# A change to a kernel

A Trainium2 kernel in raw Bass. Each change is traced through the code before it is run; then its result is given, and at the end why.

## The inputs

From the reference program:

~~~python
D_MODEL = 1024
BATCH = 1
SEQ = 512
DEPTH = 1
CHUNK = 64
Q_BLOCK = 128
EPS = 1e-6
POOL_WIDTH = D_MODEL // 4
POOL_WINDOWS = (2, 4, 8, 16)
POOL_GROUPS = len(POOL_WINDOWS)
POOL_GROUP = POOL_WIDTH // POOL_GROUPS
GLA_WIDTH = D_MODEL // 4
GLA_HEADS = 4
GLA_HEAD_DIM = GLA_WIDTH // GLA_HEADS
GLA_GATE_RANK = 16
GLA_TAU = 16.0
FOX_WIDTH = D_MODEL - POOL_WIDTH - GLA_WIDTH
FOX_HEAD_DIM = 64
FOX_HEADS = FOX_WIDTH // FOX_HEAD_DIM
D_FF = ((-(-8 * D_MODEL // 3)) + 255) // 256 * 256
IN_SIZES = (POOL_WIDTH,
            GLA_WIDTH, GLA_WIDTH, GLA_WIDTH, GLA_WIDTH,
            GLA_GATE_RANK,
            FOX_WIDTH, FOX_WIDTH, FOX_WIDTH,
            FOX_HEADS)
IN_WIDTH = sum(IN_SIZES)
MLA_HEADS = 8
MLA_NOPE = 64
MLA_ROPE = 32
MLA_V = 64
MLA_Q_RANK = 384
MLA_KV_RANK = 256
ROPE_BASE = 10000.0
MLA_WIDTH = MLA_HEADS * MLA_V
DSA_HEADS = 8
DSA_HEAD_DIM = 64
DSA_WIDTH = DSA_HEADS * DSA_HEAD_DIM
IDX_HEADS = 8
IDX_DIM = 32
TOPK_MAX = 256
REL_BUCKETS = 32
def setup_inputs(seed=0):
    out = dict(first_inputs(seed))
    for name, value in second_inputs(seed + 1).items():
        if name != "x":
            out[name + "_2"] = value
    return out
def setup_inputs(seed=0):
    import zlib
    import numpy as np
    out = dict(_drawn_inputs(seed))
    spreads = {}
    factors = {'ln1': 3.177,
     'b_a': 3.667,
     'gla_gn': 7.651,
     'ln2': 3.874,
     'norm_g_2': 4.293,
     'g_q_lat_2': 8.0,
     'g_kv_lat_2': 8.0}
    for name, (base, spread) in spreads.items():
        noise = np.random.default_rng([zlib.crc32(name.encode()), seed]).standard_normal(out[name].shape)
        drawn = base * np.exp(spread * noise) if base else spread * noise
        out[name] = __import__('jax').numpy.asarray(drawn.astype(out[name].dtype))
    for name, factor in factors.items():
        out[name] = (out[name] * factor).astype(out[name].dtype)
    return out
~~~

## The kernel

This version passes the check below. Parts that the changes do not touch are left out, as marked.

~~~python
from contextlib import ExitStack
import numpy as np
import concourse.bass as bass
from concourse import mybir
from concourse.alu_op_type import AluOpType as ALU
F32 = mybir.dt.float32
F32R = mybir.dt.float32r
BF16 = mybir.dt.bfloat16
ACT = mybir.ActivationFunctionType
AX = mybir.AxisListType.X
D = 1024
T = 512
# ... lines 13 to 41 left out
    def tick(self, *names):
        self.n += self.by
        for name in names:
            self.value[name] = self.n
        return self.sem, self.by
# ... lines 47 to 53 left out
    def wait_ge(self, *points):
        if self.counting:
            return
        need = {}
        for point in points:
            if point is None:
                continue
            signal, name = point
            value = signal.total if name is None else signal.value[name]
            if value > max(self.passed.get(id(signal), 0), need.get(id(signal), (0, 0))[1]):
                need[id(signal)] = signal, value
        for key, (signal, value) in need.items():
            self.passed[key] = value
            self.e.wait_ge(signal.sem, value)
# ... lines 68 to 73 left out
class Ring:
    def __init__(self, bufs):
        self.bufs, self.free, self.n = bufs, [None] * len(bufs), 0
    def ready(self, count=1):
        return all(self.free[(self.n + i) % len(self.bufs)] != "taken" for i in range(count))
    def take(self):
        i = self.n % len(self.bufs)
        self.n += 1
        free = self.free[i]
        assert free != "taken", "a buffer is taken before it was released"
        self.free[i] = "taken"
        return i, self.bufs[i], free
    def give(self, i, point):
        self.free[i] = point
# ... lines 88 to 109 left out
def f32(ap):
    return ap.bitcast(F32)
def turned_at(hl, kb):
    return 128 + 640 * kb if hl == 0 else 1920 - 768 * kb
def strided(t, first, step, n):
    a = t[:, first:first + 128]
    return bass.AP(tensor=a.tensor, offset=a.offset, ap=[a.ap[0], [step, n], [1, 128]])
def build(nc, wall, xT, vecs, wa, wp, relb, cf, cph, coh, cb, scratch, outT):
    plan = []
    ctx = ExitStack()
    with ctx:
        KB = 1024
        place = {"at": 16896}
        def at(name, shape, dt, off):
            return nc.alloc_sbuf_tensor_at(name, shape, dt, offset=off)
        def fixed(name, shape, dt=F32):
            size = int(np.prod(shape[1:])) * (2 if dt == BF16 else 4)
            t = at(name, shape, dt, place["at"])
            place["at"] += (size + 31) // 32 * 32
            return t
        X = fixed("X", [128, NK, T])
        HH = fixed("HH", [128, NK, T], F32R)
        HL = fixed("HL", [128, NK, T], F32R)
# ... lines 133 to 146 stand in the diff
        Rf_at = place["at"]
        Rf = fixed("Rf", [128, T])
        rtok = fixed("rtok", [128, 24])
        acc0 = fixed("acc0", [128, T])
        acc1_at = place["at"]
        acc = [acc0, fixed("acc1", [128, T])]
        sq_at = [place["at"], place["at"] + 4 * T]
        sqb = [fixed("sq0", [128, T]), fixed("sq1", [128, T])]
        tmp_at = place["at"]
        tmpb = [fixed("tmp0", [128, T]), fixed("tmp1", [128, T])]
        tmp_r = [at(f"tmp{i}_r", [128, T], F32R, tmp_at + 4 * T * i) for i in range(2)]
        small = fixed("small", [128, 32])
        wi = fixed("wi", [128, 4, 8])
        m8 = fixed("m8", [128, 8])
        sel = fixed("sel", [128, 8])
        w_sm = at("w_sm", [128, NK, 32], F32, acc1_at + KB)
        rbs = fixed("rbs", [32, 8])
        wa_sb = at("wa_sb", [128, 256], F32, Rf_at)
        wp_sb = at("wp_sb", [128, 2, 128], F32, Rf_at + KB)
        gmask = at("gmask", [128, 128], F32, acc1_at)
        gones = at("gones", [128, 128], F32, acc1_at + 512)
        R = (place["at"] + 511) // 512 * 512
        assert R + 94 * KB <= 229368, R + 94 * KB - 229368
        def sub(name, shape, dt, off):
            return at(name, shape, dt, R + int(off * KB))
        MH = sub("MH", [128, 8, T], F32R, 0)
        ML = sub("ML", [128, 8, T], F32R, 16)
        g_bc = [sub("g_bc", [128, T], F32, 8), sub("g_b2", [128, T], F32, 30)]
        g_e = [sub("g_e", [128, T], F32, 10), sub("g_e2", [128, T], F32, 26)]
        g_qi = sub("g_qi", [128, T], F32, 12)
        g_ki = sub("g_ki", [128, T], F32, 14)
        g_qe = [sub("g_qe", [128, T], F32, 72), sub("g_qe2", [128, T], F32, 24)]
        g_kh = sub("g_kh", [128, T], F32, 74)
        g_kt = sub("g_kt", [128, 4, 128], F32, 28)
        g_q = sub("g_q", [128, 2, T], F32, 32)
        g_k = sub("g_k", [128, 2, T], F32, 36)
        g_g = sub("g_g", [128, 2, T], F32, 40)
        g_v = sub("g_v", [128, 4, 256], F32, 44)
        f_st = [sub(f"f_st{i}", [128, 2, T], F32, o) for i, o in enumerate((84, 8, 32, 40))]
        f_v = sub("f_v", [128, 4, T], F32, 56)
        f_s1 = [[sub(f"f_s1{i}{hl}", [128, T], F32R, o) for hl, o in enumerate(os)] for i, os in
                enumerate(((36, 38), (44, 46)))]
        f_m1 = [[sub(f"f_m1{i}{hl}", [128, T], F32R, o) for hl, o in enumerate(os)] for i, os in
                enumerate(((76, 78), (80, 82)))]
        f_s2 = [[sub(f"f_s2{i}{hl}", [128, T], F32R, o) for hl, o in enumerate(os)] for i, os in
# ... lines 192 to 197 stand in the diff
        fw1 = sub("fw1", [128, T], F32, 4)
        fw2 = sub("fw2", [128, T], F32, 6)
        fw3 = sub("fw3", [128, T], F32, 92)
        parts = [sub(f"part{j}", [128, T], F32R, 16 + 2 * j) for j in range(3)]
        PT = sub("PT", [128, 2560], F32, 84)
        g_S = sub("g_S", [128, 8, 128], F32, 76)
        g_at = sub("g_at", [128, 2, 4, 128], F32, 80)
        icnt = sub("icnt", [128, 2, T], F32, 84)
        rset = sub("rset", [128, T], F32, 88)
        p_u = sub("p_u", [128, 2, 16 + T], F32, 48)
        p_a = [sub(f"p_a{i}", [128, 2, 16 + T], F32, 52.25 + 4.25 * i) for i in range(2)]
        smz = sub("smz", [128, T], F32, 90)
        GH = sub("GH", [128, FH, T], F32R, 0)
        GL = sub("GL", [128, FH, T], F32R, 22)
        fg = [sub(f"fg{i}", [128, T], F32, 44 + 2 * i) for i in range(3)]
        fs = [sub(f"fs{i}", [128, T], F32, 50 + 2 * i) for i in range(3)]
        fa = [sub(f"fa{i}", [128, T], F32, 56 + 2 * i) for i in range(3)]
        i_q = sub("i_q", [128, 2, T], F32, 0)
        i_s = sub("i_s", [128, T], F32, 4)
# ... lines 217 to 228 left out
        sq0, sq1 = (at(f"sq{i}_late", [128, T], F32R, o) for i, o in enumerate(sq_at))
# ... lines 230 to 239 left out
        a_k = [sub(f"a_k{i}", [128, T], F32, 54 + 4 * i) for i in range(4)]
        a_v = sub("a_v", [128, 4, T], F32, 68)
        a_half = [sub(f"a_h{i}", [128, T], F32, o) for i, o in enumerate((8, 10, 4, 6, 68, 70, 72, 74))]
        YBH = sub("YBH", [128, 4, T], F32R, 52)
        YBL = sub("YBL", [128, 4, T], F32R, 60)
        zb = [sub(f"zb{i}", [128, T], F32, 76 + 2 * i) for i in range(2)]
        Pc = [sub(f"Pc{i}", [128, T], F32, o) for i, o in enumerate((80, 82, 0))]
        g_late = [sub(f"g_late{i}", [128, T], F32, 80 + 2 * i) for i in range(4)]
        RQ = sub("RQ", [128, T], F32, 42)
        RK = sub("RK", [128, T], F32, 50)
        oh = sub("oh", [32, REL], F32, 36)
        brow = sub("brow", [8, REL], F32, 39)
        MGH = sub("MGH", [128, 8, T], F32R, 0)
        MGL = sub("MGL", [128, 8, T], F32R, 16)
        rows = nc.dram_tensor("rows", (8, REL), F32, kind="Internal").ap()
        bank = [ctx.enter_context(nc.psum_tensor(f"bank{i}", [128, 512], F32)) for i in range(8)]
        signals = []
        def signal(name, by=1):
            signals.append(Signal(ctx.enter_context(nc.semaphore(name)), by))
            return signals[-1]
# ... lines 260 to 265 stand in the diff
        keys_in = signal("keys_in", 16)
        copies_out = [signal(f"copies_out{h}", 16) for h in range(8)]
        bias_in = [signal(f"bias_in{i}", 16) for i in range(2)]
        y_out, y_out_a = signal("y_out", 16), signal("y_out_a", 16)
        w_first = signal("w_first", 16)
        w_hi, w_low_v, w_low_g = signal("w_hi"), signal("w_low_v"), signal("w_low_g")
        fill = signal("fill")
        hi, low = signal("hi"), signal("low")
        square, square_v, total_v, total_g = signal("square"), signal("square_v"), signal("total_v"), signal("total_g")
        dense, sums = signal("dense"), signal("sums")
        norm_a, norm_v = signal("norm_a"), signal("norm_v")
        out_v, out_a = signal("out_v"), signal("out_a")
        tanh, silu = signal("tanh"), signal("silu")
        forget_p, forget_a, forget_v = signal("forget_p"), signal("forget_a"), signal("forget_v")
        stack_a, stack_v = signal("stack_a"), signal("stack_v")
        bstack_a, bstack_v = signal("bstack_a"), signal("bstack_v")
        bstack_in = [signal(f"bstack_in{i}", 16) for i in range(3)]
        gla_p, gla_a, gla_v = signal("gla_p"), signal("gla_a"), signal("gla_v")
        pool_p, pool_a, pool_v, pool_g = signal("pool_p"), signal("pool_a"), signal("pool_v"), signal("pool_g")
        logits, turned, mixed = signal("logits"), signal("turned"), signal("mixed")
# ... lines 286 to 394 left out
        def norm(name, a, ready, r, n, at_eps=0, halves=None):
            i, b = column_sums(name, a, ready, halves)
            do("norm", name=name, r=r, n=n, b=b, bias=eps[:, at_eps:at_eps + 1])
            t_ring.give(i, norm_a(name + " ln"))
        def token_norm(name, of, r, at_c):
            i, t, free = tmp_ring.take()
            do("token_norm", name=name, of=of, r=r, at_c=at_c, t=t, free=free)
# ... lines 402 to 427 left out
        scaled("sm", smz[:, :], 1.0, norm=norm_a("n1"))(sm_b)
        s_ring.give(sm_i, out_v("sm"))
        for (name, _, dst, scale), b in zip(firsts, early):
            scaled(name, dst, scale, norm=norm_a("n1"))(b)
        do("ranks")
        d_ring.free = [out_v("pu0"), out_v("pu1")]
        y_ring.free = [out_v("gk0"), None]
# ... lines 435 to 444 left out
        def gla_pair(hp):
# ... lines 446 to 458 left out
            for hl in range(2):
                do("gla_cut", hp=hp, hl=hl, b=taken[hl][1])
                s_ring.give(taken[hl][0], gla_v(("att", hp, hl)))
                if hl == 0:
                    do("gla_kh", hp=hp, t4=t4)
                    tmp_ring.give(i, gla_v(("kh", hp)))
# ... lines 465 to 513 left out
        n1 = norm_a("n1")
# ... lines 515 to 727 left out
        def ffn_norm(between):
            (m1, _, free1), (m2, _, free2) = tmp_ring.take(), tmp_ring.take()
            halves = tmp_r[m1], tmp_r[m2]
            do("sums_halves", name="n2", a=acc[0], ready=total_v(("n2", 7)), hi=halves[0], lo=halves[1], free1=free1,
# ... lines 732 to 785 left out
        n3 = norm_a("n3")
        do("rel_in")
        e_ring = Ring([bank[6], bank[7], bank[0], bank[1]])
        e_ring.free = y_ring.free + d_ring.free
# ... lines 790 to 807 left out
        y_ring.free, d_ring.free = e_ring.free[0:2], e_ring.free[2:4]
# ... lines 809 to 945 left out
        i, b, free = t_ring.take()
# ... lines 947 to 949 left out
        is_ring.free = [s_ring.free[0], y_ring.free[0], s_ring.free[1], y_ring.free[1]]
        relu_ring = Ring(i_t)
        relu_ring.free = [None, None, istack_v(("q", 0)), istack_v(("q", 1))]
        weave(index_scores(), side, 1.0)
        s_ring.free, y_ring.free = is_ring.free[0::2], is_ring.free[1::2]
# ... lines 955 to 957 left out
        pc_ring.free = [None, None, idx_v((1, 7))]
# ... lines 959 to 1142 left out
        def split_low(u):
            return unit_low[u](u)
        def sync_program(q):
            e = q.e
            loads = [1]
            def load(u):
                while loads[0] <= min(u, NU - 1):
                    n = loads[0]
                    loads[0] += 1
                    if n >= NST:
                        q.wait_ge(split_low(n - NST))
                    e.dma_start(WS[:, n % NST, :], wall[n]).then_inc(*w_in[n % NST].tick(n))
            for kind, s in steps:
                if kind == "start":
                    e.dma_start(V[:, :], vecs).then_inc(*vecs_in.tick())
                    e.dma_start(WS[:, 0, 0:512], wall[0, :, 0:512]).then_inc(*w_first.tick())
                    for c in range(1, NK):
                        e.dma_start(X[:, c, :], xT[:, c, :]).then_inc(*x_in[c].tick())
                        if c == 1:
# ... lines 1162 to 1169 stand in the diff
                        q.wait_ge(fill("ranks"))
                        e.dma_start(wa_sb[32 * g:32 * g + 16, :], wa).then_inc(*consts_in.tick())
                    e.dma_start(wp_sb[:, :, :], wp).then_inc(*consts_in.tick())
                    e.dma_start(icnt[:, :, :], cph[:, 0:1024].rearrange("p (a n) -> p a n", a=2)).then_inc(
                        *consts_in.tick())
                    e.dma_start(rset[:, :], cph[:, 1024:1536]).then_inc(*consts_in.tick())
                elif kind == "split" or kind == "split_first" and s["half"]:
                    load(s.get("u", 0) + s.get("ahead", NST))
                elif kind == "rows":
                    for j in range(3):
                        q.wait_ge(forget_v(("part", j)))
                        e.dma_start(f_rows[8 * j:8 * j + 8, :], f32(parts[j][fr, :])).then_inc(*rows_in.tick())
                elif kind == "stack_rows":
                    i = s["i"]
                    for hl in range(2):
                        hd, o = 2 * s["p"] + hl, 64 - 64 * hl
                        q.wait_ge(rows_in(), fill(("stack", i, hl)), s["free"])
                        e.dma_start(f32(f_s2[i][hl][o + 3:o + 6, :]), f_rows[hd:hd + 17:8, :]).then_inc(
                            *stack_in[i][hl].tick())
# ... lines 1189 to 1211 left out
                elif kind == "rel_in":
# ... lines 1213 to 1216 left out
                    e.dma_start(RT[:, :], cf[:, 128:640]).then_inc(*rope_in.tick())
# ... lines 1218 to 1253 left out
        def tensor_program(q):
# ... lines 1255 to 1260 left out
            for kind, s in steps:
                if kind == "start":
                    q.wait_ge(fill("ones"))
                    for _ in range(10):
                        e.matmul(bank[2][:, 0:128], ones[:, :], ones[:, :], start=True, stop=True)
# ... lines 1266 to 1278 left out
                elif kind == "mm_firsts":
                    k = s["k"]
                    for t, b in zip(s["tiles"], s["b"]):
                        q.wait_ge(hi(("h1", k)), w_hi("first" if t < 4 else t // UT))
# ... lines 1283 to 1303 left out
                    b, cs = s["b"], slice(s["tb"] * 128, s["tb"] * 128 + 128)
                    for t, k in s["tiles"]:
                        wh, wl = weights(t, 256)
                        q.wait_ge(s["free"] if k == 0 else None, split_low(t // UT), low((s["x"], k)))
                        e.matmul(b[:, 0:256], xh[:, k, cs], wh, start=k == 0, stop=False)
                        e.matmul(b[:, 0:256], xh[:, k, cs], wl, start=False, stop=False)
                        m = e.matmul(b[:, 0:256], xl[:, k, cs], wh, start=False, stop=k == NK - 1)
                        if k == NK - 1:
                            ends = unit_ends([t0 for t0, _ in s["every"]], 2) if s["tb"] == 3 else []
                            m.then_inc(*dense.tick((s["name"], s["tb"]), *ends))
                elif kind == "mm_av":
                    cs = slice(s["tb"] * 128, s["tb"] * 128 + 128)
                    for t, c2, k in s["tiles"]:
                        wh, wl = weights(t, 256)
                        b = s["b"][:, 256 * c2:256 * c2 + 256]
                        q.wait_ge(s["free"], split_low(t // UT), low(("lk", k)))
                        e.matmul(b, LKH[:, k, cs], wh, start=k == 0, stop=False)
                        e.matmul(b, LKH[:, k, cs], wl, start=False, stop=False)
                        m = e.matmul(b, LKL[:, k, cs], wh, start=False, stop=k == 1)
                    ends = unit_ends([t0 for t0, _, _ in s["tiles"]], 2) if s["tb"] == 3 else []
# ... lines 1324 to 1330 stand in the diff
                            *sums.tick(s["name"]))
                    else:
                        q.wait_ge(s["ready"], s["free"], fill("ones"))
                        e.matmul(s["b"][:, :], ones[:, :], s["a"][:, :], start=True, stop=True).then_inc(
                            *sums.tick(s["name"]))
                elif kind == "gla_gate":
                    hp = s["hp"]
                    q.wait_ge(out_v("sm"), consts_in(), s["free"])
# ... lines 1339 to 1345 stand in the diff
                    m.then_inc(*gla_p.tick(("kt", s["hp"])))
                elif kind == "gla_att":
                    q.wait_ge(gla_v(("ki", s["hp"])), *s["free"])
                    for n in range(8):
                        o = slice(64 * (n % 2), 64 * (n % 2) + 64)
                        for hl in range(2):
                            r = slice(64 * hl, 64 * hl + 64)
                            m = e.matmul(s["b"][hl][o, 64 * (n // 2):64 * (n // 2) + 64], g_ki[r, 64 * n:64 * n + 64],
                                         g_qi[r, 64 * n:64 * n + 64], start=True, stop=True)
                    m.then_inc(*gla_p.tick(("att", s["hp"])))
                elif kind == "gla_kv":
                    hp = s["hp"]
                    q.wait_ge(gla_a(("kt", hp)), out_a(("gv", 3)), *s["free"])
                    for n4 in range(4):
                        for par in range(2):
                            r = slice(64 * par, 64 * par + 64)
                            m = e.matmul(s["b"][par][:, n4 * 128:n4 * 128 + 128], g_kt[r, n4, :],
                                         g_v[r, n4, hp * 128:hp * 128 + 128], start=True, stop=True)
                    m.then_inc(*gla_p.tick(("kv", hp)))
# ... lines 1365 to 1374 left out
                        m = e.matmul(b[:, 64 * n:64 * n + 64], g_S[:, n, :], g_qe[hp][:, 64 * n:64 * n + 64],
                                     start=False, stop=n == 7)
                    m.then_inc(*gla_p.tick(("y", hp)))
                elif kind == "gla_norm":
                    hp = s["hp"]
                    q.wait_ge(gla_a(("square", hp)), s["free_b2"])
                    e.matmul(s["b2"][:, :], gones[:, :], s["sq"][:, :], start=True, stop=True).then_inc(
                        *gla_p.tick(("sum", hp)))
                elif kind == "pool_out":
                    j = s["j"]
                    q.wait_ge(pool_v("end"), s["free"], consts_in())
                    e.matmul(s["b"][:, :], wp_sb[:, j, :], p_d[:, j, :], start=True, stop=True).then_inc(
                        *pool_p.tick(j))
                elif kind in ("logits_fox", "logits_mla", "logits_dsa"):
                    b, i, hl, u = s["b"], s["i"], s["hl"], s["u"]
                    n, hd = 128 * (i + 1), u[1]
                    qs = slice(i * 128, i * 128 + 128)
                    if kind == "logits_fox":
                        at_i = s["qk"]
# ... lines 1394 to 1411 stand in the diff
                    q.wait_ge(share(s["u"])(s["u"]), s["free"])
                    for kb in range(i + 1):
                        at_b = (kb if s["hl"] == 0 else i - kb) * 128
                        m = e.transpose(s["b"][:, at_b:at_b + 128], s["p"][:, kb * 128:kb * 128 + 128], ident[:, :])
                    m.then_inc(*turned.tick(s["u"]))
                elif kind == "mix":
                    a, p, b = s["a"], s["p_no"], s["b"]
                    v, v_in = {"fox": (f_v, f"fv{p // 2}"), "mla": (a_v, "av"), "dsa": (b_v, f"bv{p // 2}")}[a]
                    q.wait_ge(moved(s["u"]), out_a((v_in, 3)), s["free"])
                    for kb in range(4):
                        for hl in range(2):
                            at_pt, hd = turned_at(hl, kb), 2 * p + hl
                            m = e.matmul(b[64 * hl:64 * hl + 64, 128 * kb:512], v[:, kb, hd * 64:hd * 64 + 64],
                                         s["pt"][:, at_pt + 128 * kb:at_pt + 512], start=kb == 0, stop=kb == 3)
                    m.then_inc(*mixed.tick(s["u"]))
                elif kind == "bias_row":
                    c = s["c"]
                    q.wait_ge(rel_in(), s["free"])
                    e.matmul(s["b"][0:8, 0:320], rbs[:, :], oh[:, 320 * c:320 * c + 320], start=True,
                             stop=True).then_inc(*row_p.tick(c))
                elif kind == "index_weights":
                    q.wait_ge(out_v("is"), s["free"])
                    for tb in range(4):
                        m = e.transpose(s["b"][:, 8 * tb:8 * tb + 8], i_s[32:40, tb * 128:tb * 128 + 128],
                                        ident[32:40, 32:40])
# ... lines 1437 to 1456 left out
                elif kind == "last_sums":
                    q.wait_ge(total_v(("n4", 6)), *s["free"])
                    for h in range(2):
                        e.matmul(s["b"][h][:, 0:256], ones[:, :], acc[0][:, halves[h]], start=True, stop=False)
                elif kind == "last_sum":
                    q.wait_ge(last_a(("square", s["h"])))
                    e.matmul(s["b"][:, 0:256], ones[:, :], s["sq"][:, 0:256], start=False, stop=True).then_inc(
                        *sums.tick(("n4", s["h"])))
        def scalar_program(q):
            e = q.e
            for kind, s in steps:
# ... lines 1468 to 1478 left out
                elif kind == "halve_x":
                    c = s["c"]
                    q.wait_ge(x_in[c](), vecs_in())
                    e.activation(HH[:, c, :], X[:, c, :], ACT.Copy, scale=vec("ln1", c)).then_inc(*hi.tick(("h1", c)))
# ... lines 1483 to 1486 left out
                elif kind == "sums_halves":
                    q.wait_ge(s["ready"], s["free1"])
                    e.activation(s["hi"][:, :], s["a"][:, :], ACT.Copy).then_inc(*norm_a.tick(s["name"] + " hi"))
                elif kind == "norm":
                    name, r = s["name"], s["r"]
                    q.wait_ge(sums(name), fill("eps"), out_v(("up", 2 * FH - 1)) if name == "n3" else None)
                    e.activation(r[:, :], s["b"][:, :], ACT.Ln, scale=1.0 / s["n"], bias=s["bias"]).then_inc(
                        *norm_a.tick(name + " ln"))
                    q.wait_ge(norm_a(name + " ln"))
                    e.activation(r[:, :], r[:, :], ACT.Exp, scale=-0.5).then_inc(*norm_a.tick(name))
# ... lines 1497 to 1540 left out
                elif kind == "gla_qe":
                    q.wait_ge(gla_v(("last", s["hp"])))
                    e.activation(s["t4"][:, :], s["t4"][:, :], ACT.Exp, scale=1.0 / 16).then_inc(
                        *gla_a.tick(("kh", s["hp"])))
# ... lines 1545 to 1559 left out
                elif kind == "gla_out":
                    hp = s["hp"]
                    q.wait_ge(gla_v(("out", hp)), rows_in())
                    e.activation(MH[:, 2 + hp, :], g_q[:, hp, :], ACT.Copy).then_inc(*hi.tick(("mix", 2 + hp)))
                elif kind == "pool_out":
# ... lines 1565 to 1569 left out
                    e.activation(MH[:, j, :], s["t1"][:, :], ACT.Copy).then_inc(*hi.tick(("mix", j)))
# ... lines 1571 to 1589 left out
                elif kind == "take_y":
                    p, t1 = s["p_no"], s["t1"]
                    if s["a"] == "fox":
                        q.wait_ge(mixed(s["u"]), stack_v(("k", 3)))
                        e.activation(MH[:, 4 + p, :], s["y"][:, :], ACT.Copy).then_inc(*hi.tick(("mix", 4 + p)))
                    elif s["a"] == "mla":
                        q.wait_ge(gated_v(s["u"]), row_out())
                        e.activation(YAH[:, p, :], t1[:, :], ACT.Copy).then_inc(*hi.tick(("ya", p)))
                    else:
                        q.wait_ge(gated_v(s["u"]))
                        e.activation(YBH[:, p, :], t1[:, :], ACT.Copy).then_inc(*hi.tick(("yb", p)))
                elif kind == "halve_next":
# ... lines 1602 to 1605 left out
                    e.activation(HH[:, m, :], X[:, m, :], ACT.Copy, scale=scale).then_inc(*hi.tick((s["what"], m)))
# ... lines 1607 to 1610 left out
                elif kind == "ffn_up":
                    j, jj = s["j"], s["jj"]
                    q.wait_ge(gate_up(jj), dense(("down", 7, 0)) if s["half"] else None)
                    e.activation(GH[:, j, :], fa[jj % 3][:, :], ACT.Copy).then_inc(*hi.tick((f"gu{s['half']}", j)))
# ... lines 1615 to 1642 left out
                elif kind == "latent_high":
                    c, x = s["c"], s["x"]
                    q.wait_ge(out_v(s["name"]))
                    e.activation(HALVES[x][0][:, c, :], s["t"][:, :], ACT.Copy,
                                 scale=vec("g_kv_lat_2" if x == "lk" else "g_q_lat_2", c)).then_inc(*hi.tick((x, c)))
# ... lines 1648 to 1650 left out
                elif kind == "merge":
                    m = s["m"]
                    q.wait_ge(merge(m))
                    e.activation(MGH[:, m, :], s["q"][:, :], ACT.Copy, scale=0.5).then_inc(*hi.tick(("mg", m)))
# ... lines 1655 to 1670 left out
                elif kind == "last_sum":
                    h, r = s["h"], Rb[:, halves[s["h"]]]
                    q.wait_ge(sums(("n4", h)))
                    e.activation(r, s["b"][:, 0:256], ACT.Ln, scale=1.0 / D, bias=eps[:, 0:1]).then_inc(
                        *norm_a.tick(("n4 ln", h)))
                    q.wait_ge(norm_a(("n4 ln", h)))
                    e.activation(s["b"][:, 256:512], r, ACT.Exp, scale=-0.5).then_inc(*norm_a.tick(("n4", h)))
                    q.wait_ge(norm_a(("n4", h)))
                    e.activation(r, r, ACT.Exp, scale=-0.5).then_inc(*norm_a.tick(("n4 copy", h)))
        def vector_program(q):
            e = q.e
            for kind, s in steps:
# ... lines 1683 to 1695 left out
                    q.wait_ge(w_hi(0 if s["half"] else "first"))
                    e.tensor_tensor(WL[:, 0, cs], WS[:, 0, cs], f32(WH[:, 0, cs]), ALU.subtract).then_inc(
                        *w_low_v.tick(0 if s["half"] else "first"))
                elif kind == "halve_x":
                    c = s["c"]
                    q.wait_ge(hi(("h1", c)))
                    e.scalar_tensor_tensor(HL[:, c, :], X[:, c, :], vec("ln1", c), f32(HH[:, c, :]), ALU.mult,
                                           ALU.subtract).then_inc(*low.tick(("h1", c)))
                elif kind == "square" and s["line"] is total_v:
                    a, (what, m) = acc[0], s["key"]
                    q.wait_ge(square(s["key"]))
                    if m == 0:
                        e.tensor_copy(a[:, :], s["s"][:, :]).then_inc(*total_v.tick(s["key"]))
                    else:
                        q.wait_ge(total_v((what, m - 1)))
                        e.tensor_tensor(a[:, :], a[:, :], s["s"][:, :], ALU.add).then_inc(*total_v.tick(s["key"]))
                elif kind == "sums_halves":
                    q.wait_ge(norm_a(s["name"] + " hi"), s["free2"])
                    e.tensor_tensor(s["lo"][:, :], s["a"][:, :], f32(s["hi"][:, :]), ALU.subtract).then_inc(
# ... lines 1715 to 1721 stand in the diff
                                               op0=ALU.mult, op1=ALU.add, accum_out=rtok[:, c0 + tb:c0 + tb + 1]).then_inc(
                            *norm_v.tick(s["name"] if tb == 3 else (s["name"], tb)))
                elif kind == "square_wide":
                    m = s["m"]
                    q.wait_ge(out_v(("down", m, 1)), norm_v("wide"), s["free"])
                    e.scalar_tensor_tensor(s["s"][:, :], X[:, m, :], rtok[:, 16 + m:17 + m], X[:, m, :], ALU.mult,
                                           ALU.mult).then_inc(*square_v.tick(m))
                elif kind == "scaled":
                    q.wait_ge(dense(s["name"]), s["norm"], *(s["free"] or []))
                    e.scalar_tensor_tensor(s["dst"], s["b"][:, :], s["k"], Rb[:, :], ALU.mult, ALU.mult).then_inc(
                        *out_v.tick(s["name"]))
                elif kind == "swish":
                    q.wait_ge(tanh(s["name"]))
                    e.scalar_tensor_tensor(s["z"], s["t"][:, :], 1.0, s["z"], ALU.add, ALU.mult).then_inc(
                        *silu.tick(s["name"]))
                elif kind == "forget":
                    bf = V[fr, VEC["b_f"][0]:VEC["b_f"][0] + 1]
                    w1, w2 = fw1[fr, :], fw2[fr, :]
                    q.wait_ge(forget_a("abs"))
# ... lines 1741 to 1747 stand in the diff
                    q.wait_ge(forget_v("min"), forget_a("ln"))
                    e.tensor_tensor(w2, w2, w1, ALU.subtract).then_inc(*forget_v.tick("log"))
                    q.wait_ge(forget_v("log"), fill("w3"))
                    e.tensor_tensor_scan(F[fr, :], fw3[fr, :], w2, 0.0, ALU.mult, ALU.add).then_inc(*forget_v.tick("sum"))
                    for j in range(3):
                        q.wait_ge(forget_v(("rest", j - 1)) if j else forget_v("sum"))
                        e.tensor_copy(parts[j][fr, :], F[fr, :]).then_inc(*forget_v.tick(("part", j)))
                        if j < 2:
                            q.wait_ge(forget_v(("part", j)))
                            e.tensor_tensor(F[fr, :], F[fr, :], f32(parts[j][fr, :]), ALU.subtract).then_inc(
                                *forget_v.tick(("rest", j)))
                elif kind == "stack_low":
                    i, hl, what, st = s["i"], s["hl"], s["what"], f_st[s["p"]]
                    hd, r, o = 2 * s["p"] + hl, slice(64 * hl, 64 * hl + 64), slice(64 - 64 * hl, 128 - 64 * hl)
                    q.wait_ge(stack_a((what, hd)), s["free"])
                    if what == "q":
                        e.tensor_tensor(f_s1[i][hl][o, :], st[r, 0, :], f32(f_s1[i][hl][r, :]),
                                        ALU.subtract).then_inc(*stack_v.tick((what, hd)))
                    else:
# ... lines 1767 to 1773 left out
                elif kind == "gla_scan":
# ... lines 1775 to 1777 left out
                    q.wait_ge(gla_v(("log", hp)), consts_in())
# ... lines 1779 to 1804 left out
                elif kind == "gla_kh":
                    hp = s["hp"]
                    q.wait_ge(gla_a(("kh", hp)), gla_p(("kt", 0)) if hp else None)
                    e.tensor_tensor(g_kh[:, :], g_k[:, hp, :], s["t4"][:, :], ALU.mult).then_inc(
                        *gla_v.tick(("kh", hp)))
                elif kind == "gla_cut":
                    hp, hl = s["hp"], s["hl"]
                    q.wait_ge(gla_p(("att", hp)), fill("g_at"))
# ... lines 1813 to 1821 left out
                elif kind == "gla_kv":
                    hp = s["hp"]
                    for n in range(7):
                        for hl in range(2):
# ... lines 1826 to 1828 left out
                            q.wait_ge(gla_p(("kv", hp)), gla_v(("S", hp, n - 1, 1)) if n else fill("g_S"),
# ... lines 1830 to 1843 left out
                elif kind == "gla_out":
# ... lines 1845 to 1848 left out
                    q.wait_ge(hi(("mix", 2 + hp)))
                    e.tensor_tensor(ML[:, 2 + hp, :], o, f32(MH[:, 2 + hp, :]), ALU.subtract).then_inc(
                        *low.tick(("mix", 2 + hp)))
                elif kind == "pool_mean":
                    step = s["step"]
                    j, r, total = step // 2, slice(64 * (step % 2), 64 * (step % 2) + 64), p_a[step % 2]
                    q.wait_ge(pool_g(("sum", step)), consts_in())
# ... lines 1856 to 1862 left out
                elif kind == "pool_out":
                    j = s["j"]
                    q.wait_ge(hi(("mix", j)), rows_in())
# ... lines 1866 to 1890 left out
                elif kind == "take_y":
                    p, t1 = s["p_no"], s["t1"]
                    if s["a"] == "fox":
                        q.wait_ge(hi(("mix", 4 + p)))
                        e.tensor_tensor(ML[:, 4 + p, :], s["y"][:, :], f32(MH[:, 4 + p, :]), ALU.subtract).then_inc(
                            *low.tick(("mix", 4 + p)))
                    else:
# ... lines 1898 to 1900 left out
                        q.wait_ge(hi(key))
# ... lines 1902 to 1907 left out
                elif kind == "halve_next":
                    m = s["m"]
                    scale = vec("ln2", m) if s["what"] == "h2" else rtok[:, 8 + m:9 + m]
                    q.wait_ge(hi((s["what"], m)))
                    e.scalar_tensor_tensor(HL[:, m, :], X[:, m, :], scale, f32(HH[:, m, :]), ALU.mult,
                                           ALU.subtract).then_inc(*low.tick((s["what"], m)))
                elif kind == "ffn_gate":
                    jj = s["jj"]
                    g = fg[jj % 3]
                    q.wait_ge(dense(("gate", jj)), norm_a("n2"), gate_up(jj - 3) if jj >= 3 else None)
# ... lines 1918 to 1922 left out
                elif kind == "ffn_up":
# ... lines 1924 to 1927 left out
                    q.wait_ge(hi((f"gu{half}", j)))
# ... lines 1929 to 1996 left out
                elif kind == "latent_low":
                    c, x = s["c"], s["x"]
                    xh, xl = HALVES[x]
                    q.wait_ge(hi((x, c)))
                    e.scalar_tensor_tensor(xl[:, c, :], s["t"][:, :], vec("g_kv_lat_2" if x == "lk" else "g_q_lat_2", c),
                                           f32(xh[:, c, :]), ALU.mult, ALU.subtract).then_inc(*low.tick((x, c)))
                elif kind == "rope_q":
                    q.wait_ge(norm_a("lq"))
                    e.tensor_tensor(RQ[64:128, :], RQ[64:128, :], RT[64:128, :], ALU.mult).then_inc(*norm_v.tick("lq"))
                elif kind == "mla_k":
                    r = slice(64 * s["hl"], 64 * s["hl"] + 64)
                    q.wait_ge(dense(f"uk{s['p']}"), norm_a("lk"), s["free"])
# ... lines 2009 to 2021 left out
                elif kind == "merge":
                    m = s["m"]
                    q.wait_ge(hi(("mg", m)))
                    e.scalar_tensor_tensor(MGL[:, m, :], s["q"][:, :], 0.5, f32(MGH[:, m, :]), ALU.mult,
                                           ALU.subtract).then_inc(*low.tick(("mg", m)))
                    q.wait_ge(norm_a("n3f"))
                    e.scalar_tensor_tensor(X[:, m, :], X[:, m, :], vec("ln_f", m), Rf[:, :], ALU.mult,
                                           ALU.mult).then_inc(*last_v.tick(("x", m)))
                elif kind == "last_add":
                    h = s["h"]
                    q.wait_ge(dense(("out", 7, h)), last_v(("x", 7)))
                    e.tensor_tensor(X[:, 7, halves[h]], X[:, 7, halves[h]], s["b"][:, 0:256], ALU.add).then_inc(
                        *out_v.tick(("out", 7, h)))
                elif kind == "last_scale":
                    h, cs = s["h"], halves[s["h"]]
                    for m in s["ms"]:
                        q.wait_ge(norm_a(("n4", h)), out_v(("out", m)) if m < 7 else out_v(("out", 7, h)))
                        e.scalar_tensor_tensor(X[:, m, cs], X[:, m, cs], vec("final_g_2", m), s["b"][:, 256:512], ALU.mult,
                                               ALU.mult).then_inc(*last_v.tick((m, h)))
        def gpsimd_program(q):
            e = q.e
            before = [None]
            def tick(signal, *names):
                before[0] = signal(names[0])
                return signal.tick(*names)
            for kind, s in steps:
                if kind == "start":
# ... lines 2049 to 2056 stand in the diff
                    q.wait_ge(before[0])
                    e.memset(wa_sb[:, :], 0.0).then_inc(*tick(fill, "ranks"))
                    q.wait_ge(before[0])
                    e.memset(g_S[:, :, :], 0.0).then_inc(*tick(fill, "g_S"))
                    q.wait_ge(before[0])
# ... lines 2062 to 2067 stand in the diff
                        for c in range(4):
                            cs = slice(256 * c, 256 * c + 256)
                            q.wait_ge(before[0], w_hi(u))
                            e.tensor_tensor(WL[:, u % NW, cs], WS[:, u % NST, cs], f32(WH[:, u % NW, cs]),
                                            ALU.subtract).then_inc(*tick(w_low_g, u if c == 3 else (u, c)))
                elif kind in ("stack_fill", "stack_fill_late"):
                    for i, hl in ((1, 1),) if kind == "stack_fill_late" else ((0, 0), (0, 1), (1, 0)):
                        o = 64 - 64 * hl
                        q.wait_ge(before[0], gla_p(("y", 1)) if (i, hl) == (1, 1) else pool_v("end"))
                        e.memset(f32(f_s2[i][hl][o:o + 64, :]), 0.0).then_inc(*tick(fill, ("zero q", i, hl)))
                        q.wait_ge(before[0])
                        e.memset(f32(f_m2[i][hl][o:o + 64, :]), 0.0).then_inc(*tick(fill, ("zero k", i, hl)))
                        q.wait_ge(before[0])
                        e.memset(f32(f_s2[i][hl][o:o + 6, :]), -1.0).then_inc(*tick(fill, ("minus", i, hl)))
                        q.wait_ge(before[0])
                        e.memset(f32(f_m2[i][hl][o:o + 6, :]), 1.0).then_inc(*tick(fill, ("stack", i, hl)))
                elif kind == "pool_sums":
                    for n, b in enumerate((p_u, *p_a)):
                        q.wait_ge(before[0])
                        e.memset(b[:, :, 0:16], 0.0).then_inc(*tick(pool_g, ("zero", n)))
                    src, w = p_u, 1
                    for step in range(4):
                        dst = p_a[step % 2]
                        own = slice(step // 2, 2)
                        for c in range(2):
                            cs, back = slice(16 + 256 * c, 272 + 256 * c), slice(16 + 256 * c - w, 272 + 256 * c - w)
                            q.wait_ge(before[0], out_v("pu1"), pool_g(("sum", step - 1)) if step else pool_g(("zero", 2)))
# ... lines 2095 to 2098 left out
                elif kind == "square_wide" or kind == "square" and s["line"] is total_g:
                    what, m = s["key"] if kind == "square" else ("n3", s["m"])
                    a = acc[1] if what in ("n3", "lk") else acc[0]
                    q.wait_ge(before[0], square(s["key"]) if kind == "square" else square_v(m))
                    if m == 0:
                        e.tensor_copy(a[:, :], s["s"][:, :]).then_inc(*tick(total_g, (what, m)))
                    else:
                        q.wait_ge(before[0], total_g((what, m - 1)))
                        e.tensor_tensor(a[:, :], a[:, :], s["s"][:, :], ALU.add).then_inc(*tick(total_g, (what, m)))
                elif kind == "ffn_up":
                    jj = s["jj"]
                    a = fa[jj % 3]
                    q.wait_ge(before[0], out_v(("up", jj)))
                    e.tensor_tensor(a[:, :], a[:, :], fg[jj % 3][:, :], ALU.mult).then_inc(*tick(gate_up, jj))
                elif kind == "merge":
                    m, h = s["m"], s["q"]
                    q.wait_ge(before[0], out_v(("ogb", m)))
                    e.tensor_tensor(h[:, :], a_half[m][:, :], h[:, :], ALU.add).then_inc(*tick(merge, m))
                elif kind == "mask_bias":
                    hd, i = s["hd"], s["i"]
                    n = 128 * (i + 1)
                    q.wait_ge(before[0], bias_in[hd % 2](hd), topk(("mask", i)), s["free"])
                    e.tensor_tensor(s["dst"][:, :], s["t"][:, 512 - n:512], nmask[:, OFF[i]:OFF[i] + n], ALU.add).then_inc(
                        *tick(masked, (hd, i)))
                elif kind == "last_scale_g":
                    h, cs = s["h"], halves[s["h"]]
                    for m in s["ms"]:
                        q.wait_ge(before[0], norm_a(("n4 copy", h)), last_a(("weighted", m)))
# ... lines 2127 to 2148 left out
def rope_table():
# ... lines 2150 to 2153 left out
    out = np.ones((128, T), np.float32)
# ... lines 2155 to 2165 left out
def constants():
    p = np.arange(128)
    cf = np.zeros((128, 896), np.float32)
    cf[:, 0:128] = np.eye(128, dtype=np.float32)
    cf[:, 128:640] = rope_table()
    keep = (p % 64)[:, None] <= np.arange(64)[None, :]
    cf[:, 640:704] = np.where(keep, np.float32(3.0e38), np.float32(0))
    cf[:, 704:768] = np.where(keep, np.float32(-3.0e38), np.float32(0))
    cf[:, 768:896] = (p[:, None] // 64 == p[None, :] // 64)
# ... lines 2175 to 2185 left out
    cb = np.zeros((128, 3, 128), np.float32)
    cb[:, 0] = np.eye(128)
    cb[:, 1] = np.where(p[None, :] <= p[:, None], 0.0, -BIG)
    cb[:, 2] = np.where(p[None, :] // 64 <= p[:, None] // 64, 0.0, -BIG)
    return cf, cph, coh, cb.astype(_mybir.dt.np(_mybir.dt.bfloat16))
def kernel(**inputs):
# ... lines 2192 to 2207 left out
    cf = give("cf", (128, 896), F32)
    cph = give("cph", (128, 1536), F32)
    coh = give("coh", (32, REL), F32)
    cb = give("cb", (128, 3, 128), BF16)
    scratch = nc.dram_tensor("scratch", (8, 128, REL), F32, kind="Internal").ap()
    outT = nc.dram_tensor("outT", (128, NK, T), F32, kind="ExternalOutput").ap()
    plan = build(nc, wall, xT, vecs, wa, wp, relb, cf, cph, coh, cb, scratch, outT)
# ... lines 2215 to 2226 left out
    for name, (at, n) in VEC.items():
        g = a[name].reshape(-1)
        if name == "b_f":
            v[32:40, at] = g
        else:
            v[:, at:at + n] = g.reshape(n, 128).T
# ... lines 2233 to 2240 left out
    arrays["cf"], arrays["cph"], arrays["coh"], arrays["cb"] = constants()
# ... lines 2242 to 2244 left out
~~~

## The check

Each version is built for the chip and then run in the instruction-level simulator with its race detector on. The run must end, and the outputs must be finite and agree with the reference within bounds. A version can fail by a data race, a semaphore race, a deadlock, NaN or inf, wrong values, a read of memory that it has not written, or a refusal by the build. The simulator fills memory that was never written with NaN and refuses most reads of bytes that still belong to an earlier tile.

## Change 1, to the kernel above

~~~diff
--- before.py
+++ after.py
@@ -133,14 +133,14 @@
         WS = fixed("WS", [128, NST, UT * 128])
         WH = fixed("WH", [128, NW, UT * 128], F32R)
         WL = fixed("WL", [128, NW, UT * 128], F32R)
-        ident = fixed("ident", [128, 128])
+        marks = fixed("marks", [128, 3, 128], F32R)
+        ident = f32(marks[:, 0, :])
         RT_at = place["at"]
         RT = fixed("RT", [128, T])
         bias_2 = at("bias_2", [128, 384], F32, RT_at)
         f_rows = at("f_rows", [24, T], F32, RT_at)
-        identb = fixed("identb", [128, 3, 128], BF16)
-        ones = fixed("ones", [128, 128])
         ones_r = fixed("ones_r", [128, 128], F32R)
+        ones = f32(ones_r[:, :])
         V = fixed("V", [128, NVEC])
         eps = fixed("eps", [128, 2])
         Rb = fixed("Rb", [128, T])
@@ -192,6 +192,7 @@
                 enumerate(((48, 52), (64, 72)))]
         f_m2 = [[sub(f"f_m2{i}{hl}", [128, T], F32R, o) for hl, o in enumerate(os)] for i, os in
                 enumerate(((50, 54), (66, 74)))]
+        marks_b = sub("marks_b", [128, 3, 128], BF16, 0)
         p_d = sub("p_d", [128, 2, T], F32, 68)
         Pb = [sub(f"Pb{i}", [128, T], F32, 68 + 2 * i) for i in range(2)]
         F = sub("F", [128, T], F32, 22)
@@ -260,6 +261,7 @@
         x_in = [signal(f"x_in{c}", 16) for c in range(NK)]
         w_in = [signal(f"w_in{k}", 16) for k in range(NST)]
         vecs_in, consts_in, rel_in = signal("vecs_in", 16), signal("consts_in", 16), signal("rel_in", 16)
+        marks_in = signal("marks_in", 16)
         rows_in, stack_in = signal("rows_in", 16), [[signal(f"stack_in{i}{hl}", 16) for hl in range(2)] for i in range(2)]
         rope_in, row_out = signal("rope_in", 16), signal("row_out", 16)
         index_in = [signal(f"index_in{j}", 16) for j in range(2)]
@@ -1162,8 +1164,7 @@
                             e.dma_start(WS[:, 0, 512:1024], wall[0, :, 512:1024]).then_inc(*w_in[0].tick(0))
                         elif c in (2, 4):
                             load(c // 2)
-                    e.dma_start(ident[:, :], cf[:, 0:128]).then_inc(*consts_in.tick())
-                    e.dma_start(identb[:, :, :], cb).then_inc(*consts_in.tick())
+                    e.dma_start(marks_b[:, :, :], cb).then_inc(*marks_in.tick())
                     e.dma_start(gmask[:, :], cf[:, 640:768]).then_inc(*consts_in.tick())
                     e.dma_start(gones[:, :], cf[:, 768:896]).then_inc(*consts_in.tick())
                     for g in range(4):
@@ -1324,7 +1325,7 @@
                     m.then_inc(*dense.tick(("av", s["tb"]), *ends))
                 elif kind == "sums":
                     if s["halves"]:
-                        q.wait_ge(norm_a(s["name"] + " hi"), s["free"], fill("ones_r"))
+                        q.wait_ge(norm_a(s["name"] + " hi"), s["free"], fill("ones"))
                         e.matmul(s["b"][:, :], ones_r[:, :], s["halves"][0][:, :], start=True, stop=False)
                         q.wait_ge(norm_v(s["name"] + " lo"))
                         e.matmul(s["b"][:, :], ones_r[:, :], s["halves"][1][:, :], start=False, stop=True).then_inc(
@@ -1339,7 +1340,7 @@
                     e.matmul(s["b"][:, :], wa_sb[:, hp * 128:hp * 128 + 128], smz[:, :], start=True,
                              stop=True).then_inc(*gla_p.tick(("gate", hp)))
                 elif kind == "gla_turn":
-                    q.wait_ge(gla_v(("kh", s["hp"])), s["free"], consts_in())
+                    q.wait_ge(gla_v(("kh", s["hp"])), s["free"], fill("marks"))
                     for tb in range(4):
                         cs = slice(tb * 128, tb * 128 + 128)
                         m = e.transpose(s["b"][:, cs], g_kh[:, cs], ident[:, :])
@@ -1394,18 +1395,18 @@
                         q.wait_ge(stack_v(("k", hd)), stack_in[at_i][hl](hd // 2), s["free"])
                         e.matmul(b[:, 0:n], f_s1[at_i][hl][:, qs], f_m1[at_i][hl][:, 0:n], start=True, stop=False)
                         e.matmul(b[:, 0:n], f_s2[at_i][hl][:, qs], f_m2[at_i][hl][:, 0:n], start=False, stop=False)
-                        m = e.matmul(b[:, qs], identb[:, 0, :], identb[:, 1, :], start=False, stop=True)
+                        m = e.matmul(b[:, qs], marks[:, 0, :], marks[:, 1, :], start=False, stop=True)
                     elif kind == "logits_mla":
                         q.wait_ge(out_v(f"uq{hd}"), rope("end"), keys_in(), s["free"])
                         e.matmul(b[:, 0:n], s["qk"][0][:, qs], s["qk"][1][:, 0:n], start=True, stop=False)
-                        m = e.matmul(b[:, qs], identb[:, 0, :], identb[:, 2, :], start=False, stop=True)
+                        m = e.matmul(b[:, qs], marks[:, 0, :], marks[:, 2, :], start=False, stop=True)
                     else:
                         at_i = s["qk"]
                         q.wait_ge(bstack_v(("k", hd)), bstack_in[at_i](hd), s["free"])
                         e.matmul(b[:, 0:n], b_s1[at_i][:, qs], b_m1[at_i][:, 0:n], start=True, stop=False)
                         m = e.matmul(b[:, 0:n], b_s1[at_i][:, qs], b_m2[at_i][:, 0:n], start=False, stop=i > 0)
                         if i == 0:
-                            m = e.matmul(b[:, qs], identb[:, 0, :], identb[:, 2, :], start=False, stop=True)
+                            m = e.matmul(b[:, qs], marks[:, 0, :], marks[:, 2, :], start=False, stop=True)
                     m.then_inc(*logits.tick(u))
                 elif kind == "turn":
                     i = s["i"]
@@ -1715,7 +1716,7 @@
                         *norm_v.tick(s["name"] + " lo"))
                 elif kind == "token_norm":
                     r, t, c0 = s["r"], s["t"], s["at_c"]
-                    q.wait_ge(norm_a(s["of"]), consts_in(), s["free"])
+                    q.wait_ge(norm_a(s["of"]), fill("marks"), s["free"])
                     for tb in range(4):
                         cs = slice(tb * 128, tb * 128 + 128)
                         e.tensor_tensor_reduce(out=t[:, cs], in0=r[:, cs], in1=ident[:, :], scale=1.0, scalar=0.0,
@@ -1741,7 +1742,7 @@
                     e.tensor_scalar(w2, s["b"][fr, :], bf, 0.0, ALU.add, ALU.min).then_inc(*forget_v.tick("min"))
                 elif kind == "ranks":
                     ranks = ident[:, :].rearrange("p (g c) -> p c g", c=32)[:, 16:24, :]
-                    q.wait_ge(consts_in())
+                    q.wait_ge(fill("marks"))
                     e.tensor_reduce(sel[:, :], ranks, AX, ALU.add).then_inc(*forget_v.tick("sel"))
                 elif kind == "forget_sum":
                     w1, w2 = fw1[fr, :], fw2[fr, :]
@@ -2049,8 +2050,6 @@
                     q.wait_ge(before[0])
                     e.memset(ones[:, :], 1.0).then_inc(*tick(fill, "ones"))
                     q.wait_ge(before[0])
-                    e.tensor_copy(ones_r[:, :], ones[:, :]).then_inc(*tick(fill, "ones_r"))
-                    q.wait_ge(before[0])
                     e.memset(eps[:, 0:1], EPS).then_inc(*tick(fill, "eps 1"))
                     q.wait_ge(before[0])
                     e.memset(eps[:, 1:2], EPS * EPS).then_inc(*tick(fill, "eps"))
@@ -2062,6 +2061,8 @@
                     e.memset(g_at[:, :, :, :], 0.0).then_inc(*tick(fill, "g_at"))
                     q.wait_ge(before[0])
                     e.memset(fw3[fr, :], 1.0).then_inc(*tick(fill, "w3"))
+                    q.wait_ge(before[0], marks_in())
+                    e.tensor_copy(marks[:, :, :], marks_b[:, :, :]).then_inc(*tick(fill, "marks"))
                 elif kind == "split":
                     u = s["u"]
                     if unit_low[u] is w_low_g:
~~~

### Trace

1. The diff, hunk by hunk.
- Hunk 1: `ident`, `identb` and `ones` are no longer tensors of their own. `marks` [128, 3, 128] F32R is new, `ident` is `f32(marks[:, 0, :])`, and `ones` is `f32(ones_r[:, :])`.
- Hunk 2: `marks_b` [128, 3, 128] BF16 sits at R + 0, 768 bytes per partition.
- Hunk 3: new DMA semaphore `marks_in`, step 16.
- Hunk 4: the DMAs into `ident` and `identb` on `consts_in` are replaced by one DMA of `cb` into `marks_b` on `marks_in`.
- Hunk 5: `sums` with halves waits on `fill("ones")` in place of `fill("ones_r")`.
- Hunk 6: `gla_turn` waits on `fill("marks")` in place of `consts_in()`.
- Hunk 7: the three mask matmuls take F32R `marks` slices in place of BF16 `identb`.
- Hunks 8 and 9: `token_norm` and `ranks` wait on `fill("marks")` in place of `consts_in()`.
- Hunk 10: the copy into `ones_r` is removed.
- Hunk 11: GpSimd copies `marks_b` into `marks` and ticks `fill("marks")`.

2. Space. Before: 512 + 768 + 512 + 512 = 2304 bytes. After: `marks` 3 × 128 × 4 = 1536, plus `ones_r` 512, is 2048. The fixed area shrinks by 256 bytes, so the assert on `R + 94 * KB` still holds. The shift is a multiple of 32, so every later tensor keeps its alignment.

3. Semaphore counts. `consts_in` loses two increments of 16. `consts_in()` passes no name, so `wait_ge` uses `signal.total`, and the target follows the number of ticks. `marks_in` has one DMA and one wait at 16, the full count. `fill` loses one tick and gains one. No printed line still names `"ones_r"` as a point. The new copy waits on `before[0]`, the `w3` memset, so the `fill` increments stay in sequence.

4. Can `fill("marks")` close a cycle of waits? The copy waits on `marks_in()`. The `marks_b` DMA is issued before the sync queue's `q.wait_ge(fill("ranks"))`. The loads ahead of it, `load(1)` and `load(2)`, wait on `split_low(n - NST)` only when `n >= NST`. The value of NST is left out. The old program held the same loads ahead of `consts_in`, but there GpSimd did not wait on the sync queue inside "start". If `load(2)` waited on a GpSimd split, the new wait would hang, since that split follows "start" in GpSimd's program. That needs NST ≤ 2 and `unit_low[0]` to be `w_low_g`. The printed Vector code ticks `w_low_v` for unit 0, so unit 0 is split by Vector, and with NST = 2 no cycle forms. Both `fill("ranks")` (the `wa_sb` memset) and `fill("ones")` precede the new wait, so neither is held up.

5. Who else owns bytes R + 0 to R + 768? `MH[:, 0, :]`, `GH`, `i_q`, `Pc[2]` and `MGH` start at offset 0. `fw1` begins at 4 KiB, clear of the range. Lines 192 to 197 put nothing else there. The earliest printed writer is `e.activation(MH[:, j, :], s["t1"][:, :], ACT.Copy)` in `pool_out` at j = 0. Is it ordered after GpSimd's read of `marks_b`? The chain runs backwards as follows. The tensor `pool_out` waits on `pool_v("end")`. Vector's `pool_mean` waits on `pool_g(("sum", step))`. The first memset of `pool_sums` waits on `before[0]`, and every GpSimd instruction waits on its predecessor's completion, so the chain passes through `fill("marks")`. The scalar waits at lines 1565 to 1569 are left out, but that step consumes the `pool_p` matmul. The overwrite therefore follows the read, and `GH`, `i_q` and `MGH` come later still.

6. Readers of `ident` that once leaned on `consts_in`.
- `ranks`, `token_norm` and `gla_turn` now wait on `fill("marks")` directly.
- `turn` and `index_weights` on TensorE carry no such wait. They are covered once the tensor queue has passed the wait in `gla_turn`. `logits_fox` needs `stack_in`, whose DMA waits on `fill(("stack", i, hl))`, a GpSimd tick chained after `"marks"`. `turn` needs the logits, so it is covered too. `logits_mla`, `logits_dsa` and `index_weights` belong to the second block, later on the same queue.
- `mm` steps in lines 1266 to 1303 are partly left out.

7. Waits removed with `consts_in()`. Did a later reader of `gmask`, `gones`, `icnt` or `rset` depend on them? On Vector, `gla_scan` waits on `consts_in()` and `pool_mean` does too, and `gla_cut` follows `gla_scan` through the `ki` and `att` points. On TensorE, `gla_gate` and `pool_out` keep `consts_in()`, and `gla_norm`, the reader of `gones`, comes after `gla_gate`. A write hazard remains to test: `wa_sb` and `wp_sb` alias `Rf`, and `gmask` and `gones` alias `acc1`. Their later writers named in the printed lines (`n3`, `lk`, `n3f`) follow the GLA and pool readers, which follow `consts_in`. Nothing is left uncovered here.

8. `ones`. `e.memset(ones[:, :], 1.0)` now writes all 128 × 128 elements of `ones_r` through an F32 view. 1.0 is exact in any rounding. The warm-up matmuls wait on `fill("ones")`, and both branches of `sums` wait on it. Is a memset through an F32 view legal as the producer of an F32R matmul operand? The printed `e.memset(f32(f_s2[i][hl][o:o + 6, :]), -1.0)` has exactly this form, on a tensor that `logits_fox` reads as F32R, and it gets through the build. The reverse, an F32 matmul reading an F32R tensor through a bitcast, is new for `ones`. It is 4 bytes on both sides and element-aligned. The Trainium skill does not say that it is refused.

9. `marks`. GpSimd copies BF16 to F32R, SBUF to SBUF, 384 elements per partition, same partitions. It has no PSUM operand, and the removed copy shows GpSimd writing an F32R output. The DMA is BF16 to BF16, so it needs no cast; the Trainium skill, "DMA: Bandwidth & Descriptors", confines casting to GpSimd's queue. The values are 0, 1 and the BF16 rounding of -BIG, all carried exactly into four bytes. `cb[:, 0] = np.eye(128)` equals the old `cf[:, 0:128]`. All three slices are written before the first read.

10. Mask matmuls. For i = 0 the output is `b[:, 0:128]`, for i = 1 `b[:, 128:256]`, for i = 3 `b[:, 384:512]`, each inside the columns `0:n` that the `start=True` matmul wrote. The Trainium skill, "PSUM — Partial Sum Buffer", states that a matmul without the first flag adds where the written-bit is set, so the mask accumulates as before. Both operands are F32R, 128 × 128, at byte offsets 0, 512 and 1024. Each output is 1 × mask plus zeros, the same finite number as before. The neighbouring matmuls in `logits_fox` already use F32R on both sides with n = 128 at i = 0, so that width is accepted. The transposes take F32 data with the F32 view `ident`, including `ident[32:40, 32:40]`, a slice of an access pattern whose partition step is one row of 384 elements.

11. Weighing. No race, cycle or wrong value follows from the printed lines. The residual risks, in order: a build check on F32R views feeding transposes and F32 matmuls, then a reader of `ident` or a tenant of offset 0 in omitted lines. The riskiest new access is `marks_b` over `MH[:, 0, :]`, closed by `q.wait_ge(pool_g(("sum", step)), consts_in())` together with the `before[0]` chain. The version is expected to pass.

Verdict before the run: it passes the check (chance of passing: 77 in 100).

### Result

The version passed the check. It also gave the right result on a Trainium2 chip.

## Why change 1 passed

A near version read memory that it had not written, or went out of bounds:

~~~text
RuntimeError: Attempt to read data for sbuf tensor ident_56 (id: 13) accessed memory that's potentially conflicting with
  - marks_55 (line 124, 
~~~

From that version to this one:

~~~diff
--- before.py
+++ after.py
@@ -134,14 +134,12 @@
         WH = fixed("WH", [128, NW, UT * 128], F32R)
         WL = fixed("WL", [128, NW, UT * 128], F32R)
-        marks_at = place["at"]
         marks = fixed("marks", [128, 3, 128], F32R)
-        ident = at("ident", [128, 128], F32, marks_at)
+        ident = f32(marks[:, 0, :])
         RT_at = place["at"]
         RT = fixed("RT", [128, T])
         bias_2 = at("bias_2", [128, 384], F32, RT_at)
         f_rows = at("f_rows", [24, T], F32, RT_at)
-        ones_at = place["at"]
-        ones = fixed("ones", [128, 128])
-        ones_r = at("ones_r", [128, 128], F32R, ones_at)
+        ones_r = fixed("ones_r", [128, 128], F32R)
+        ones = f32(ones_r[:, :])
         V = fixed("V", [128, NVEC])
         eps = fixed("eps", [128, 2])
~~~

The weakest place is the new pair of names over shared bytes: `ident` over the first slice of `marks`, and `ones` over `ones_r`. The only writer of the identity is `e.tensor_copy(marks[:, :, :], marks_b[:, :, :])`, which writes under the name `marks`.

The near version made the view a second tensor: `ident = at("ident", [128, 128], F32, marks_at)`. No printed line writes that tensor, so a read of it finds 512 bytes per partition that belong to `marks`. The message names this pair: a read of `ident_56` conflicting with `marks_55`. It does not name the reading instruction.

The rule comes from the message and the stated check: the simulator tracks bytes by tensor and refuses most reads of bytes another tensor holds. `ident = f32(marks[:, 0, :])` is `ap.bitcast(F32)` on an access pattern of `marks`, so writer and readers share one tensor. `ones = f32(ones_r[:, :])` does the same for the memset; the near version's separate `ones_r` would likely have failed alike (not run).

The order comes from `q.wait_ge(before[0], marks_in())` ahead of the copy and `fill("marks")` in `ranks`, `token_norm` and `gla_turn`. With those waits the near version's bytes would likely have been right on a chip (not run). This version was right on one.

The trace in hindsight. Steps 8 to 10 decided it, reading `ones` and `ident` as views of the tensors that get written, but no step said that a separately allocated alias is refused; step 11 ranked `marks_b` over `MH` riskiest. Step 8 is right that a TensorE read of an F32R tensor through an F32 view is new for `ones`; it is equally new for `ident`, which step 10 covers. Step 4's condition on `unit_low[0]` fits NST = 2 only: with NST = 1, `load(2)` would wait on `split_low(1)`. The sums 2304, 2048 and 256 recount. Steps 4 (NST, `unit_low`), 5 (scalar `pool_out` waits), 6 and 7 rested on left-out lines. The result settles that the build accepts the F32 views and that no cycle forms through `fill("marks")`.

To carry over. When a change merges two SBUF constants of different dtype into the same bytes, check that the second name is a bitcast view of the tensor that is written, not a second allocation at the same offset, and that each reader waits on the new writer's tick or is ordered after such a wait.
